# A change to a kernel

A Trainium2 kernel in Tile. Each change is traced through the code before it is run; then its result is given, and at the end why.

## The inputs

From the reference program:

~~~python
D_MODEL = 1024
BATCH = 1
SEQ = 256
DEPTH = 1
MLA_HEADS = 8
MLA_NOPE = 64
MLA_ROPE = 32
MLA_V = 64
Q_LORA = 256
KV_LORA = 128
ROPE_THETA = 10000.0
ATTN_Q_BLOCK = 128
MOBA_HEADS = 8
MOBA_HD = 64
MOBA_BLOCK = 256
MOBA_TOPK = 3
MOBA_Q_CHUNK = 16
D_FF = 2816
CONV_W = 3
MIX_W = MLA_HEADS * MLA_V + MOBA_HEADS * MOBA_HD
MOBA_W = MOBA_HEADS * MOBA_HD
IN_COLS = Q_LORA + KV_LORA + MLA_ROPE + 3 * MOBA_W
SPLITS = [Q_LORA, Q_LORA + KV_LORA, Q_LORA + KV_LORA + MLA_ROPE,
          Q_LORA + KV_LORA + MLA_ROPE + MOBA_W, Q_LORA + KV_LORA + MLA_ROPE + 2 * MOBA_W]
EPS = 1e-5
kernel_name = "hymba_mla_moba_deepnorm_convffn"
_first_inputs = setup_inputs
_narrow_inputs = setup_inputs
~~~

The reference program's inputs, by name, type and shape:

~~~text
x: float32 [1, 256, 1024]
w_in: float32 [1, 1024, 1952]
q_norm_g: float32 [1, 256]
w_uq: float32 [1, 256, 768]
kv_norm_g: float32 [1, 128]
w_ukv: float32 [1, 128, 1024]
w_o: float32 [1, 1024, 1024]
ln1_g: float32 [1, 1024]
ln1_b: float32 [1, 1024]
w_up: float32 [1, 1024, 5632]
conv_w: float32 [1, 3, 5632]
conv_b: float32 [1, 5632]
w_down: float32 [1, 2816, 1024]
ln2_g: float32 [1, 1024]
ln2_b: float32 [1, 1024]
~~~

## The kernel

This version passes the check below.

~~~python
from contextlib import ExitStack, nullcontext
import numpy as np
import concourse.bass as bass
import concourse.tile as tile
from concourse import mybir
from concourse._compat import with_exitstack
F32 = mybir.dt.float32
F32R = mybir.dt.float32r
AF = mybir.ActivationFunctionType
ALU = mybir.AluOpType
P = 128
S = 256
D = 1024
NT = S // P
KT = D // P
QL, KVL, RO, NOPE, VD, H = 256, 128, 32, 64, 64, 8
QKD = NOPE + RO
HD = 64
NC0 = QL + KVL + RO
FF = 2816
NF = FF // P
HALF = 512
EPS = 1e-5
ALPHA = 2.0 ** 0.25
NEG = -1.0e30
CH = 1024
C_CHUNKS = ((0, 1), (1, 2), (3, 2), (5, 2), (7, 1))
V_CHUNKS = ((0, 2), (2, 2), (4, 2), (6, 2))
TURN_AFTER = 4
LAG = 2
BEFORE = 2
A0, A4 = 2, 0
WARM = (6, 5)
WARM_NARROW = 3
HELD = 6
HALVES = ((0, 512), (512, 512))
COLS = ((HALVES, HALVES), (HALVES, ((0, 512), (512, 256), (768, 256))))
ATTW_BUFS = 2
FILL = (8000, 1500, 1500, 1700)
EARLY = 1
NARROW = 1
RES = 8
RAW_BUFS, HI_BUFS, LO_BUFS = 7, 7, 7
@with_exitstack
def layer_kernel(ctx: ExitStack, tc: tile.TileContext, a, out):
    nc = tc.nc
    const = ctx.enter_context(tc.tile_pool(name="const", bufs=1))
    raws = ctx.enter_context(tc.tile_pool(name="raws", bufs=RAW_BUFS))
    his = ctx.enter_context(tc.tile_pool(name="his", bufs=HI_BUFS))
    los = ctx.enter_context(tc.tile_pool(name="los", bufs=LO_BUFS))
    acts = ctx.enter_context(tc.tile_pool(name="acts", bufs=1))
    ps_acc = ctx.enter_context(tc.tile_pool(name="ps_acc", bufs=4, space=bass.MemoryType.PSUM))
    ps_wk = ctx.enter_context(tc.tile_pool(name="ps_wk", bufs=4, space=bass.MemoryType.PSUM))
    def acc_tile(name):
        return ps_acc.tile([P, HALF], F32, tag="acc", name=name)
    def wk_tile(name):
        return ps_wk.tile([P, HALF], F32, tag="wk", name=name)
    def row_tiles(name, i):
        tiles = {}
        for t in range(NT):
            for c, (o, n) in enumerate(COLS[i][t]):
                tiles[t, o] = wk_tile(f"{name}{t}{o}") if c == 2 else acc_tile(f"{name}{t}{o}")
        return tiles
    def load(src, n, name):
        raw = raws.tile([P, CH], F32, tag="raw", name="r_" + name)
        load.last = nc.sync.dma_start(raw[:, :n], src)
        return raw
    def split(raw, n, name, hi=None, lo=None, parts=1):
        if hi is None:
            hi = his.tile([P, CH], F32R, tag="hi", name="h_" + name)
            lo = los.tile([P, CH], F32R, tag="lo", name="l_" + name)
        for i in range(parts):
            c = slice(i * n // parts, (i + 1) * n // parts)
            nc.scalar.copy(hi[:, c], raw[:, c])
            nc.vector.tensor_sub(lo[:, c], raw[:, c], hi[:, c].bitcast(F32))
        return hi, lo
    def load_split(src, n, name, parts=1):
        return split(load(src, n, name), n, name, parts=parts)
    zero = const.tile([P, P], F32, name="zero")
    nc.vector.memset(zero, 0.0)
    def keep_warm(n, name, cols=P):
        warm = wk_tile(name)
        for _ in range(n):
            tc.keep_in_program_order(nc.tensor.matmul(warm[:, :cols], zero, zero[:, :cols], start=True, stop=True))
    keep_warm(WARM[0], "warm0")
    keep_warm(WARM_NARROW, "warm0n", P // 2)
    tabs = const.tile([P, 4], F32, name="tabs")
    def preload(func, i, after=None):
        with tc.issue_after(after.ins) if after else nullcontext():
            nc.scalar.activation(tabs[:, i:i + 1], zero[:, 0:1], func)
    preload(AF.Sqrt, 0)
    att = tc.tile_pool(name="att", bufs=1)
    att_pool = att.__enter__()
    w2 = tc.tile_pool(name="attw", bufs=ATTW_BUFS)
    attw = w2.__enter__()
    sm = tc.tile_pool(name="attsm", bufs=6)
    attsm = sm.__enter__()
    xraw = att_pool.tile([P, KT, S], F32, tag="m8b", name="xraw")
    x2 = acts.tile([P, KT, 2, S], F32R, tag="x", name="x2")
    xhi, xlo = x2[:, :, 0, :], x2[:, :, 1, :]
    wc = {}
    for k0, n in C_CHUNKS:
        ks = slice(k0, k0 + n)
        nc.sync.dma_start(xraw[:, ks, :], a["xT"][:, ks, :])
        wr = load(a["w_c"][:, k0 * NC0:(k0 + n) * NC0], n * NC0, f"wc{k0}")
        hi, lo = his.tile([P, CH], F32R, tag="hi", name=f"h_wc{k0}"), los.tile([P, CH], F32R, tag="lo", name=f"l_wc{k0}")
        for j in range(n):
            k, o = k0 + j, slice(j * NC0, (j + 1) * NC0)
            split(xraw[:, k, :], S, f"x{k}", xhi[:, k, :], xlo[:, k, :])
            split(wr[:, o], NC0, f"wc{k}", hi[:, o], lo[:, o])
            wc[k] = hi, lo, j * NC0
    dist = att_pool.tile([P, 3 * P], F32, name="dist")
    nc.gpsimd.iota(dist[:, 0:P], pattern=[[-1, P]], base=0, channel_multiplier=1,
                   allow_small_or_imprecise_dtypes=True)
    nc.gpsimd.iota(dist[:, P:], pattern=[[-1, 2 * P]], base=P, channel_multiplier=1,
                   allow_small_or_imprecise_dtypes=True)
    mask = att_pool.tile([P, 3 * P], F32, name="mask")
    nc.gpsimd.memset(mask, 0.0)
    for t in (mask, dist):
        fill = NEG if t is not dist else -NEG
        nc.gpsimd.affine_select(t[:, 0:P], t[:, 0:P], pattern=[[-1, P]], compare_op=ALU.is_ge,
                                fill=fill, base=0, channel_multiplier=1)
        nc.gpsimd.affine_select(t[:, P:], t[:, P:], pattern=[[-1, 2 * P]], compare_op=ALU.is_ge,
                                fill=fill, base=P, channel_multiplier=1)
    ident = const.tile([P, P], F32, name="ident")
    nc.gpsimd.memset(ident, 0.0)
    nc.gpsimd.affine_select(ident, ident, pattern=[[-1, P]], compare_op=ALU.not_equal, fill=1.0,
                            base=0, channel_multiplier=1)
    vecs = const.tile([P, 19], F32, name="vecs")
    nc.gpsimd.dma_start(vecs, a["vecs"])
    cw = const.tile([P, 2 * NF, 4], F32, name="cw")
    rt = const.tile([P, 2, NT, RO // 2], F32, name="rt")
    nc.gpsimd.dma_start(rt, a["rope"])
    qtab = const.tile([P, 2, S], F32, name="qtab")
    epsc = const.tile([P, 1], F32, name="epsc")
    nc.gpsimd.memset(epsc, EPS)
    qg, kvg = vecs[:, 0:2], vecs[:, 2:3]
    g1T, b1T = vecs[:, 3:11], vecs[:, 11:19]
    MSC = HD ** -0.5
    def alibi(h):
        tab = attw.tile([P, 3 * P], F32, tag="tab", name=f"tab{h}")
        slope = 2.0 ** (-8.0 * (h + 1) / H)
        nc.gpsimd.tensor_scalar(tab, dist, -slope / MSC, None, op0=ALU.mult)
        return tab
    pc = [acc_tile(f"pc{t}") for t in range(NT)]
    for k in range(KT):
        hi, lo, o = wc[k]
        for t in range(NT):
            tk = slice(t * P, (t + 1) * P)
            nc.tensor.matmul(pc[t][:, :NC0], xhi[:, k, tk], hi[:, o:o + NC0], start=(k == 0), stop=False)
            nc.tensor.matmul(pc[t][:, :NC0], xhi[:, k, tk], lo[:, o:o + NC0], start=False, stop=False)
            nc.tensor.matmul(pc[t][:, :NC0], xlo[:, k, tk], hi[:, o:o + NC0], start=False, stop=(k == KT - 1))
    kr = att_pool.tile([P, NT, RO], F32, name="kr")
    ccn = att_pool.tile([P, 2 * NT * (QL + KVL)], F32, tag="m8a", name="ccn")
    NCC = NT * (QL + KVL)
    cn = ccn[:, :NCC].rearrange("p (t c) -> p t c", t=NT)
    junk = att_pool.tile([P, QL + KVL], F32, name="junk")
    ss = att_pool.tile([P, NT, 2], F32, name="ss")
    for t in range(NT):
        nc.scalar.copy(kr[:, t, :], pc[t][:, QL + KVL:NC0])
        for j, (o, n) in enumerate(((0, QL), (QL, KVL))):
            nc.scalar.activation(junk[:, o:o + n], pc[t][:, o:o + n], AF.Square, accum_out=ss[:, t, j:j + 1])
            root = nc.scalar.activation(ss[:, t, j:j + 1], ss[:, t, j:j + 1], AF.Sqrt, bias=epsc, scale=1.0 / n)
            nc.vector.reciprocal(ss[:, t, j:j + 1], ss[:, t, j:j + 1])
            nc.vector.tensor_scalar(cn[:, t, o:o + n], pc[t][:, o:o + n], ss[:, t, j:j + 1], None, op0=ALU.mult)
    preload(AF.Exp, 1, after=root)
    hf = RO // 2
    k1, k2 = kr[:, :, :hf], kr[:, :, hf:]
    cos, sin = rt[:, 0], rt[:, 1]
    rtmp = att_pool.tile([P, 4, NT, hf], F32, name="rtmp")
    krr = att_pool.tile([P, NT, 1, RO], F32, name="krr")
    kr4 = att_pool.tile([P, NT, 4, RO], F32, name="kr4")
    for i, (u, v) in enumerate(((k1, cos), (k2, sin), (k1, sin), (k2, cos))):
        nc.gpsimd.tensor_tensor(rtmp[:, i], u, v, op=ALU.mult)
    nc.gpsimd.tensor_tensor(krr[:, :, 0, :hf], rtmp[:, 0], rtmp[:, 1], op=ALU.subtract)
    nc.gpsimd.tensor_tensor(krr[:, :, 0, hf:], rtmp[:, 2], rtmp[:, 3], op=ALU.add)
    nc.gpsimd.tensor_copy(kr4, krr.to_broadcast([P, NT, 4, RO]))
    v_a = att_pool.tile([P, NT, H // 2, 3, VD], F32, name="v_a")
    v_b = att_pool.tile([P, NT, H // 2, 3, VD], F32, name="v_b")
    for v in (v_a, v_b):
        nc.gpsimd.memset(v[:, :, :, 1, :], 0.0)
    NB = (QL + KVL) // P
    cT = ccn[:, NCC:].rearrange("p (b t) -> p b t", b=NB)
    chl = att_pool.tile([P, 2, NB, S], F32R, name="chl")
    chi, clo = chl[:, 0], chl[:, 1]
    def turn_latents():
        for b0 in range(0, NB, 2):
            pt = wk_tile(f"pct{b0}")
            for b in range(b0, min(b0 + 2, NB)):
                for t in range(NT):
                    o = (b - b0) * S + t * P
                    tc.keep_in_program_order(nc.tensor.transpose(pt[:, o:o + P], cn[:, t, b * P:(b + 1) * P], ident))
                g = qg[:, b:b + 1] if b < 2 else kvg
                nc.vector.tensor_scalar(cT[:, b, :], pt[:, (b - b0) * S:(b - b0 + 1) * S], g, None, op0=ALU.mult)
        nc.scalar.copy(chi, cT)
        nc.vector.tensor_sub(clo, cT, chi.bitcast(F32))
    pv = [acc_tile(f"pv{t}") for t in range(NT)]
    for k0, n in V_CHUNKS:
        hi, lo = load_split(a["w_v"][:, k0 * HALF:(k0 + n) * HALF], n * HALF, f"wv{k0}", parts=n)
        for k in range(k0, k0 + n):
            o = (k - k0) * HALF
            for t in range(NT):
                tk = slice(t * P, (t + 1) * P)
                for i, (st, mv) in enumerate(((xhi, hi), (xhi, lo), (xlo, hi))):
                    tc.keep_in_program_order(nc.tensor.matmul(pv[t], st[:, k, tk], mv[:, o:o + HALF],
                                                              start=(k == 0 and i == 0), stop=(k == KT - 1 and i == 2)))
            if k == TURN_AFTER:
                turn_latents()
    for t in range(NT):
        nc.scalar.copy(v_b[:, t, :, 0:3:2, :], pv[t].rearrange("p (h j c) -> p h j c", j=2, c=VD))
    with tc.issue_after(load.last.ins):
        nc.sync.dma_start(qtab, a["qtab"])
        nc.sync.dma_start(cw, a["cw"])
    qT = att_pool.tile([P, H, S], F32, tag="m8a", name="qT")
    kT = att_pool.tile([P, 2, H // 2, S], F32, tag="m8b", name="kT")
    uq = [load_split(a["w_uq"][k], H * P, f"wuq{k}") for k in range(2)]
    ukv = load_split(a["w_ukv"], CH, "wukv")
    def key_rows():
        pkr = wk_tile("pkr")
        for t in range(NT):
            nc.tensor.transpose(pkr[:, t * P:(t + 1) * P], kr4[:, t].rearrange("p r c -> p (r c)"), ident)
        ksb = att_pool.tile([P, 1, S], F32, name="ksb")
        nc.scalar.copy(ksb[:, 0, :], pkr[:, :S])
        for j, rows in enumerate((slice(NOPE, P), slice(0, NOPE))):
            nc.gpsimd.tensor_copy(kT[rows, j], ksb[rows].to_broadcast([NOPE, H // 2, S]))
    pinned = False
    def mm(*args, **kw):
        ins = nc.tensor.matmul(*args, **kw)
        return tc.keep_in_program_order(ins) if pinned else ins
    def gen_k(pr):
        hi, lo = ukv
        pk = acc_tile(f"pk{pr}")
        for i in range(2):
            ks = slice((pr + i) * P, (pr + i + 1) * P)
            o = pk[:, i * S:(i + 1) * S]
            mm(o, hi[:, ks], chi[:, 2, :], start=True, stop=False)
            yield S
            mm(o, lo[:, ks], chi[:, 2, :], start=False, stop=False)
            yield S
            mm(o, hi[:, ks], clo[:, 2, :], start=False, stop=True)
            yield S
        for j in range(2):
            rows = slice(j * NOPE, (j + 1) * NOPE)
            nc.scalar.copy(kT[rows, j, pr:pr + 2, :].rearrange("p h t -> p (h t)"), pk[rows, :])
    def gen_q(pr):
        pq = acc_tile(f"pq{pr}")
        for j in range(2):
            o = pq[:, j * S:(j + 1) * S]
            hs = slice((2 * pr + j) * P, (2 * pr + j + 1) * P)
            for k in range(2):
                hi, lo = uq[k]
                mm(o, hi[:, hs], chi[:, k, :], start=(k == 0), stop=False)
                yield S
                mm(o, lo[:, hs], chi[:, k, :], start=False, stop=False)
                yield S
                mm(o, hi[:, hs], clo[:, k, :], start=False, stop=(k == 1))
                yield S
        nc.vector.tensor_tensor(qT[:, 2 * pr:2 * pr + 2, :], pq.rearrange("p (h t) -> p h t", h=2), qtab, op=ALU.mult)
    def gen_va(t):
        tk = slice(t * P, (t + 1) * P)
        hi, lo = ukv
        pk = acc_tile(f"pva{t}")
        mm(pk, chi[:, 2, tk], hi[:, HALF:], start=True, stop=False)
        yield HALF
        mm(pk, chi[:, 2, tk], lo[:, HALF:], start=False, stop=False)
        yield HALF
        mm(pk, clo[:, 2, tk], hi[:, HALF:], start=False, stop=True)
        yield HALF
        nc.scalar.copy(v_a[:, t, :, 0:3:2, :], pk.rearrange("p (h j c) -> p h j c", j=2, c=VD))
    aThi = att_pool.tile([P, KT, S], F32R, name="aThi")
    aTlo = att_pool.tile([P, KT, S], F32R, name="aTlo")
    def softmax(psc, tab, scale, name):
        s = attw.tile([P, 3 * P], F32, tag="s", name="s" + name)
        st = attsm.tile([P, 8], F32, tag="st", name="st" + name)
        for j, sl in ((0, slice(0, P)), (1, slice(P, 3 * P))):
            nc.vector.tensor_tensor_reduce(s[:, sl], psc[:, sl], tab[:, sl], scale=-scale, scalar=3.0e38,
                                           op0=ALU.add, op1=ALU.min, accum_out=st[:, j:j + 1])
        for j, sl in ((0, slice(0, P)), (1, slice(P, 3 * P))):
            nc.scalar.activation(s[:, sl], s[:, sl], AF.Exp, bias=st[:, j:j + 1], scale=-1.0,
                                 accum_out=st[:, 4 + j:5 + j])
        nc.vector.reciprocal(st[:, 6:8], st[:, 4:6])
        p = attw.tile([P, 3 * P], F32, tag="p", name="p" + name)
        for j, sl in ((0, slice(0, P)), (1, slice(P, 3 * P))):
            nc.vector.tensor_scalar(p[:, sl], s[:, sl], st[:, 6 + j:7 + j], None, op0=ALU.mult)
        return p
    def finish_pair(po, i):
        nc.scalar.copy(aThi[:, i, :], po[:, :S])
        nc.vector.tensor_sub(aTlo[:, i, :], po[:, :S], aThi[:, i, :].bitcast(F32))
    qz = att_pool.tile([P, H, S], F32, name="qz")
    for j in range(2):
        nc.gpsimd.memset(qz[(1 - j) * HD:(2 - j) * HD, j::2, :], 0.0)
    kb = att_pool.tile([P, H // 2, S], F32, name="kb")
    po2 = wk_tile("po2").rearrange("p (b t) -> p b t", b=2)
    NP = H // 2
    class Head:
        def __init__(self, i):
            self.i, self.h, self.b = i, i % H, i >= H
            self.pr, self.j = self.h // 2, self.h % 2
            self.name = f"{'ab'[self.b]}{self.h}"
        def scores(self):
            pr, j = self.pr, self.j
            if self.b:
                q, k, tab, scale = qz[:, self.h, :], kb[:, pr, :], alibi(self.h), MSC
            else:
                q, k, tab, scale = qT[:, self.h, :], kT[:, j, pr, :], mask, QKD ** -0.5
            self.ps = wk_tile("sc" + self.name)
            mm(self.ps[:, 0:P], q[:, 0:P], k[:, 0:P], start=True, stop=True)
            mm(self.ps[:, P:3 * P], q[:, P:S], k, start=True, stop=True)
            self.p = softmax(self.ps, tab, scale, self.name)
        def transposes(self):
            for c in range(3):
                cs = slice(c * P, (c + 1) * P)
                tc.keep_in_program_order(nc.tensor.transpose(self.ps[:, cs], self.p[:, cs], ident))
            self.pT = attw.tile([P, 3 * P], F32, tag="pT", name="pT" + self.name)
            nc.scalar.copy(self.pT, self.ps[:, :3 * P])
        def values(self):
            v = v_b if self.b else v_a
            po = po2[:, self.pr % 2, :]
            v0, v1 = (v[:, t, self.pr, self.j:self.j + 2, :].rearrange("p j c -> p (j c)") for t in range(NT))
            mm(po[:, 0:S], v0, self.pT[:, 0:S], start=(self.j == 0), stop=False)
            mm(po[:, P:S], v1, self.pT[:, S:S + P], start=False, stop=(self.j == 1))
            if self.j == 1:
                finish_pair(po, self.pr + (NP if self.b else 0))
    def gen_qk(w, pr):
        hi, lo = load_split(a["w_qk"][w * 4 + pr], CH, f"wqk{w}{pr}")
        pp = acc_tile(f"pqk{w}{pr}")
        for k in range(KT):
            ks = slice(k * P, (k + 1) * P)
            for i, (wt, xt) in enumerate(((hi, xhi), (hi, xlo), (lo, xhi))):
                mm(pp[:, :S], wt[:, ks], xt[:, k, :], start=(k == 0 and i == 0), stop=(k == KT - 1 and i == 2))
                yield S
        if w:
            nc.scalar.copy(kb[:, pr, :], pp[:, :S])
        else:
            for j in range(2):
                rows = slice(j * HD, (j + 1) * HD)
                nc.scalar.copy(qz[rows, 2 * pr + j, :], pp[rows, :S])
    pm = {}
    wo = {}
    def gen_wo(k, t, cols=None):
        if not pm:
            pm.update(row_tiles("pm", 0))
        if k not in wo:
            wo[k] = load_split(a["w_o"][k], CH, f"wo{k}")
        hi, lo = wo[k]
        tk = slice(t * P, (t + 1) * P)
        for i, (st, mv) in enumerate(((aThi, hi), (aThi, lo), (aTlo, hi))):
            for o, n in cols or COLS[0][t]:
                mm(pm[t, o][:, :n], st[:, k, tk], mv[:, o:o + n],
                   start=(k == 0 and i == 0), stop=(k == KT - 1 and i == 2))
                yield n
    todo = [("q1", gen_q(1), 0)] + [(f"va{t}", gen_va(t), 0) for t in range(NT)] + [("k2", gen_k(2), 0)]
    todo += [(f"q{pr}", gen_q(pr), 0) for pr in (2, 3)]
    todo += [(f"qk{w}{pr}", gen_qk(w, pr), 0) for pr in range(NP) for w in range(2)][EARLY:]
    todo += [(f"wo{k}{t}", gen_wo(k, t), 2 * k + 2) for k in range(NP) for t in range(NT)]
    todo += [(f"wo{k}0", gen_wo(k, 0), 2 * k + 2) for k in range(NP, KT - 1)]
    done = set()
    over = 0
    def fill(rows=0, until=()):
        while todo and (rows > 0 or any(u not in done for u in until)):
            name, gen, after = todo[0]
            if after > over:
                return
            n = next(gen, None)
            if n is None:
                done.add(name)
                todo.pop(0)
            else:
                rows -= n
    def needs(i):
        pr = (i % H) // 2
        if i >= H:
            return [f"qk{w}{pr}" for w in range(2) if pr * 2 + w >= EARLY]
        return [f"q{pr}"] * (pr > 0) + ["k2"] * (pr > 1)
    def run(gen):
        for _ in gen:
            pass
    key_rows()
    run(gen_k(0))
    run(gen_q(0))
    for i in range(EARLY):
        run(gen_qk(i % 2, i // 2))
    pinned = True
    heads = [Head(i) for i in range(2 * H)]
    for i in range(2 * H + 2):
        if i < 2 * H:
            fill(until=needs(i))
            heads[i].scores()
            fill(FILL[0] if i == 0 else FILL[1])
        if 2 <= i:
            fill(until=["va0", "va1"])
            heads[i - 2].values()
            over = i - 1
            fill(FILL[2])
        if 1 <= i <= 2 * H:
            heads[i - 1].transposes()
            fill(FILL[3])
    fill(1 << 30)
    x_sb = att_pool.tile([P, NT, D], F32, tag="m8b", name="x_sb")
    for t in range(NT):
        nc.gpsimd.dma_start(x_sb[:, t, :], a["x"][:, t, :])
    late = [(k, 1, (grp,)) for grp in COLS[0][1] for k in range(NP, KT)]
    for k, t, cols in late[:2] + [(KT - 1, 0, None)] + late[2:]:
        run(gen_wo(k, t, cols))
    r = acts.tile([P, NT, D], F32, tag="r", name="r")
    x1 = acts.tile([P, KT, 2, S], F32R, tag="x", name="x1")
    x1hi, x1lo = x1[:, :, 0, :], x1[:, :, 1, :]
    lnst = acts.tile([P, 2, NT, 32], F32, tag="lnst", name="lnst")
    pin = tc.keep_in_program_order
    def ln_add(i, t, j, dst, res, acc):
        o, n = COLS[i][t][j]
        sl = slice(o, o + n)
        pin(nc.vector.scalar_tensor_tensor(dst[:, sl], res[:, sl], ALPHA, acc[t, o][:, :n], op0=ALU.mult, op1=ALU.add))
    def ln_part(i, t, j, src):
        w = min(n for _, n in COLS[i][t])
        o, n = COLS[i][t][j]
        for c in range(o // w, (o + n) // w):
            pin(nc.vector.bn_stats(lnst[:, i, t, c * 6:c * 6 + 6], src[:, c * w:(c + 1) * w]))
    def ln_root(i, t):
        st = lnst[:, i, t, :]
        c = D // min(n for _, n in COLS[i][t])
        pin(nc.vector.bn_aggr(st[:, 24:26], st[:, 0:c * 6].rearrange("p (c s) -> p c s", c=c)))
        pin(nc.scalar.activation(st[:, 26:27], st[:, 25:26], AF.Sqrt, bias=epsc))
    def ln_scale(i, t):
        st = lnst[:, i, t, :]
        pin(nc.vector.reciprocal(st[:, 26:27], st[:, 26:27]))
        return st[:, 24:25], st[:, 26:27], st[:, 27:28]
    def ln_shift(mu, rs, nm):
        pin(nc.vector.scalar_tensor_tensor(nm, mu, -1.0, rs, op0=ALU.mult, op1=ALU.mult))
    r0, r1 = r[:, 0, :], r[:, 1, :]
    halves = [slice(hf * HALF, (hf + 1) * HALF) for hf in range(2)]
    for hf in range(2):
        ln_add(0, 0, hf, r0, x_sb[:, 0, :], pm)
    for hf in range(2):
        ln_part(0, 0, hf, r0)
    ln_root(0, 0)
    ln_add(0, 1, 0, r1, x_sb[:, 1, :], pm)
    mu, rs, nm = ln_scale(0, 0)
    ln_shift(mu, rs, nm)
    for sl in halves:
        pin(nc.scalar.activation(r0[:, sl], r0[:, sl], AF.Identity, bias=nm, scale=rs))
    ln_part(0, 1, 0, r1)
    for j in range(1, len(COLS[0][1])):
        ln_add(0, 1, j, r1, x_sb[:, 1, :], pm)
        ln_part(0, 1, j, r1)
    class Turned:
        def __init__(self, t, k0, n, tile_fn):
            self.t, self.k0, self.n = t, k0, n
            self.ks, self.tk = slice(k0, k0 + n), slice(t * P, (t + 1) * P)
            self.ps = tile_fn(f"x1t{t}{k0}")
            self.x1T = attw.tile([P, n, P], F32, tag=f"x1T{t}", bufs=KT // n, name=f"x1T{t}{k0}")
            for i in range(n):
                c = slice((k0 + i) * P, (k0 + i + 1) * P)
                tc.keep_in_program_order(nc.tensor.transpose(self.ps[:, i * P:(i + 1) * P], r[:, t, c], ident))
        def affine(self, on_act, lo=0, hi=None):
            for i in range(self.n)[lo:hi]:
                k = self.k0 + i
                src, dst = self.ps[:, i * P:(i + 1) * P], self.x1T[:, i, :]
                if on_act:
                    pin(nc.scalar.activation(dst, src, AF.Identity, bias=b1T[:, k:k + 1], scale=g1T[:, k:k + 1]))
                else:
                    pin(nc.vector.tensor_scalar(dst, src, g1T[:, k:k + 1], b1T[:, k:k + 1],
                                                op0=ALU.mult, op1=ALU.add))
        def high(self):
            return pin(nc.scalar.copy(x1hi[:, self.ks, self.tk], self.x1T))
        def low(self, eng):
            return pin(eng.tensor_tensor(x1lo[:, self.ks, self.tk], self.x1T,
                                         x1hi[:, self.ks, self.tk].bitcast(F32), op=ALU.subtract))
    a0, a4 = Turned(0, 0, 4, wk_tile), Turned(0, 4, 4, wk_tile)
    keep_warm(WARM[1], "warm1")
    a0.affine(True, 0, A0)
    ln_root(0, 1)
    a0.affine(True, A0)
    a0.high()
    a0.low(nc.gpsimd)
    a4.affine(False, 0, A4)
    mu, rs, nm = ln_scale(0, 1)
    for sl in halves:
        pin(nc.vector.tensor_scalar(r1[:, sl], r1[:, sl], mu, rs, op0=ALU.subtract, op1=ALU.mult))
    tiles = [Turned(1, k0, 2, wk_tile if k0 < 4 else acc_tile) for k0 in range(0, KT, 2)]
    a4.affine(False, A4)
    tiles[0].affine(True)
    tiles[0].high()
    a4.high()
    a4.low(nc.gpsimd)
    for i in range(1, 4):
        tiles[i].affine(False)
        tiles[i - 1].low(nc.vector)
        last_a = tiles[i].high()
    last_v = tiles[3].low(nc.vector)
    sm.__exit__(None, None, None)
    w2.__exit__(None, None, None)
    att.__exit__(None, None, None)
    ff = ctx.enter_context(tc.tile_pool(name="ff", bufs=2))
    ff1 = ctx.enter_context(tc.tile_pool(name="ff1", bufs=1))
    lnv = ff1.tile([P, 4, D], F32, name="lnv")
    preload(AF.Silu, 3, after=last_a)
    pd = row_tiles("pd", 1)
    def late_split(raw, n, name, pin):
        if not pin:
            return split(raw, n, name)
        with tc.issue_after(last_a.ins), tc.issue_after(last_v.ins):
            return split(raw, n, name)
    def up(f, w):
        raw = load(a["w_up"][f, :, w, :], CH, f"wu{f}{w}")
        hi, lo = late_split(raw, CH, f"wu{f}{w}", pin=1 <= f <= 2 and (f, w) != (1, 0))
        ph = wk_tile(f"ph{f}{w}")
        if f < NARROW or (f, w) == (NF - 1, 1):
            for k in range(KT):
                ks = slice(k * P, (k + 1) * P)
                nc.tensor.matmul(ph[:, :S], hi[:, ks], x1hi[:, k, :], start=(k == 0), stop=False)
                nc.tensor.matmul(ph[:, :S], lo[:, ks], x1hi[:, k, :], start=False, stop=False)
            for k in range(KT):
                ks = slice(k * P, (k + 1) * P)
                nc.tensor.matmul(ph[:, :S], hi[:, ks], x1lo[:, k, :], start=False, stop=(k == KT - 1))
            h = ph[:, :S]
        else:
            for k in range(KT):
                ks = slice(k * P, (k + 1) * P)
                nc.tensor.matmul(ph, hi[:, ks], x1[:, k].rearrange("p i t -> p (i t)"), start=(k == 0), stop=False)
            for k in range(KT):
                ks = slice(k * P, (k + 1) * P)
                nc.tensor.matmul(ph[:, :S], lo[:, ks], x1hi[:, k, :], start=False, stop=(k == KT - 1))
            hb = ff.tile([P, S], F32, tag=f"hb{w}", name=f"hb{f}{w}")
            nc.scalar.copy(hb, ph[:, S:])
            h = ff.tile([P, S], F32, tag=f"h{w}", name=f"h{f}{w}")
            nc.vector.tensor_tensor(h, ph[:, :S], hb, op=ALU.add)
        c = cw[:, w * NF + f, :]
        hc = ff.tile([P, S], F32, tag=f"hc{w}", name=f"hc{f}{w}")
        nc.scalar.activation(hc, h, AF.Identity, bias=c[:, 3:4], scale=c[:, 2:3])
        for j in (1, 2):
            nc.vector.scalar_tensor_tensor(hc[:, j:S], h[:, 0:S - j], c[:, 2 - j:3 - j], hc[:, j:S],
                                           op0=ALU.mult, op1=ALU.add)
        return hc
    def gate(f):
        hg = up(f, 0)
        hu = up(f, 1)
        nc.scalar.activation(hg, hg, AF.Silu)
        gt = ff.tile([P, S], F32, tag="gt", name=f"gt{f}")
        nc.vector.tensor_tensor(gt, hg, hu, op=ALU.mult)
        ghi = ff.tile([P, S], F32R, tag="ghi", bufs=HELD + LAG, name=f"ghi{f}")
        glo = ff.tile([P, S], F32R, tag="glo", bufs=HELD + LAG, name=f"glo{f}")
        rounded = nc.scalar.copy(ghi, gt)
        if f == NF - 1:
            preload(AF.Sqrt, 2, after=rounded)
        nc.vector.tensor_sub(glo, gt, ghi.bitcast(F32))
        return ghi, glo
    in_order = False
    def down_step(f, t, g, w, cols=None):
        (ghi, glo), (hi, lo) = g, w
        tk = slice(t * P, (t + 1) * P)
        for i, (st, mv) in enumerate(((ghi, hi), (ghi, lo), (glo, hi))):
            for o, n in cols or COLS[1][t]:
                ins = nc.tensor.matmul(pd[t, o][:, :n], st[:, tk], mv[:, o:o + n],
                                 start=(f == 0 and i == 0), stop=(f == NF - 1 and i == 2))
                if in_order:
                    tc.keep_in_program_order(ins)
    held = {}
    def down(f, g):
        raw = load(a["w_down"][f], CH, f"wd{f}")
        if f < NF - HELD:
            w = late_split(raw, CH, f"wd{f}", pin=f < 2)
        else:
            w = split(raw, CH, f"wd{f}", *(ff1.tile([P, CH], F32R, name=f"{c}d{f}") for c in ("h", "l")))
        down_step(f, 0, g, w)
        if f < NF - HELD:
            down_step(f, 1, g, w)
        else:
            held[f] = (g, w)
    gates = {}
    for f in range(NF):
        gates[f] = gate(f)
        if f >= LAG:
            down(f - LAG, gates.pop(f - LAG))
        if f == 4:
            for i in range(4):
                nc.sync.dma_start(lnv[:, i, :], a["ln"][i:i + 1, :].to_broadcast([P, D]))
        if RES <= f < RES + 2 * NT:
            t, i = divmod(f - RES, 2)
            nc.vector.tensor_tensor(r[:, t, :], r[:, t, :], lnv[:, i, :], op=(ALU.mult, ALU.add)[i])
    in_order = True
    for f in range(NF - LAG, NF - 1):
        down(f, gates.pop(f))
    late = [(f, grp) for grp in COLS[1][1] for f in range(NF - HELD, NF)]
    def late_steps(n):
        for f, grp in late[:n]:
            down_step(f, 1, *held[f], cols=(grp,))
        del late[:n]
    late_steps(BEFORE)
    down(NF - 1, gates.pop(NF - 1))
    late_steps(len(late))
    def centre(y, sl, mu):
        pin(nc.vector.scalar_tensor_tensor(y[:, sl], y[:, sl], mu, lnv[:, 2, sl], op0=ALU.subtract, op1=ALU.mult))
    def scale(y, sl, rs):
        pin(nc.vector.scalar_tensor_tensor(y[:, sl], y[:, sl], rs, lnv[:, 3, sl], op0=ALU.mult, op1=ALU.add))
    def store(t, sl):
        nc.sync.dma_start(out[t * P:(t + 1) * P, sl], r[:, t, sl])
    for hf in range(2):
        ln_add(1, 0, hf, r0, r0, pd)
    for hf in range(2):
        ln_part(1, 0, hf, r0)
    ln_root(1, 0)
    ln_add(1, 1, 0, r1, r1, pd)
    mu, rs, nm = ln_scale(1, 0)
    ln_shift(mu, rs, nm)
    sl = halves[1]
    nc.scalar.activation(r0[:, sl], r0[:, sl], AF.Identity, bias=nm, scale=rs)
    nc.gpsimd.tensor_tensor(r0[:, sl], r0[:, sl], lnv[:, 2, sl], op=ALU.mult)
    nc.gpsimd.tensor_tensor(r0[:, sl], r0[:, sl], lnv[:, 3, sl], op=ALU.add)
    store(0, sl)
    centre(r0, halves[0], mu)
    ln_part(1, 1, 0, r1)
    scale(r0, halves[0], rs)
    store(0, halves[0])
    for j in range(1, len(COLS[1][1])):
        ln_add(1, 1, j, r1, r1, pd)
        ln_part(1, 1, j, r1)
    ln_root(1, 1)
    mu = lnst[:, 1, 1, 24:25]
    centre(r1, halves[0], mu)
    _, rs, _ = ln_scale(1, 1)
    scale(r1, halves[0], rs)
    store(1, halves[0])
    centre(r1, halves[1], mu)
    for sl in (slice(HALF, HALF + S), slice(HALF + S, D)):
        scale(r1, sl, rs)
        store(1, sl)
def _layout(x, w_in, q_norm_g, w_uq, kv_norm_g, w_ukv, w_o, ln1_g, ln1_b,
            w_up, conv_w, conv_b, w_down, ln2_g, ln2_b):
    c = np.ascontiguousarray
    f = lambda v: np.asarray(v, np.float32)
    x, wi = f(x)[0], f(w_in)[0]
    arr = {}
    arr["x"] = c(x.reshape(NT, P, D).transpose(1, 0, 2))
    arr["xT"] = c(x.T.reshape(KT, P, S).transpose(1, 0, 2))
    tok = lambda w: c(w.reshape(KT, P, w.shape[1]).transpose(1, 0, 2).reshape(P, -1))
    arr["w_c"] = tok(wi[:, :NC0])
    arr["w_v"] = tok(wi[:, NC0 + 2 * H * HD:])
    wqk = wi[:, NC0:NC0 + 2 * H * HD]
    arr["w_qk"] = c(wqk.reshape(KT, P, 8, P).transpose(2, 1, 0, 3).reshape(8, P, CH))
    wq = f(w_uq)[0].reshape(2, P, H, QKD)
    hr = RO // 2
    nope, rot = wq[..., :NOPE], wq[..., list(range(NOPE, QKD)) + list(range(NOPE + hr, QKD)) + list(range(NOPE, NOPE + hr))]
    even, odd = np.concatenate([nope, rot], -1), np.concatenate([rot, nope], -1)
    arr["w_uq"] = c(np.stack([even[:, :, 0::2], odd[:, :, 1::2]], 3).reshape(2, P, H * P))
    wk = f(w_ukv)[0].reshape(KVL, H, NOPE + VD)
    arr["w_ukv"] = c(np.concatenate([wk[:, :, :NOPE].reshape(KVL, -1), wk[:, :, NOPE:].reshape(KVL, -1)], 1))
    arr["w_o"] = c(f(w_o)[0].reshape(KT, P, D))
    arr["w_up"] = c(f(w_up)[0].reshape(KT, P, 2, NF, P).transpose(3, 1, 2, 0, 4).reshape(NF, P, 2, CH))
    arr["w_down"] = c(f(w_down)[0].reshape(NF, P, D))
    col = lambda v: f(v)[0].reshape(-1, P).T
    arr["vecs"] = c(np.concatenate([col(q_norm_g), col(kv_norm_g), col(ln1_g), col(ln1_b)], 1))
    arr["cw"] = c(np.concatenate([f(conv_w)[0], f(conv_b)[0][None]], 0).reshape(4, 2 * NF, P).transpose(2, 1, 0))
    arr["ln"] = c(np.stack([f(ln1_g)[0], f(ln1_b)[0], f(ln2_g)[0], f(ln2_b)[0]]))
    hf = RO // 2
    inv = (np.float32(10000.0) ** (-np.arange(hf, dtype=np.float32) / np.float32(hf))).astype(np.float32)
    ang = np.arange(S, dtype=np.float32)[:, None] * inv[None, :]
    cs = np.stack([np.cos(ang), np.sin(ang)]).astype(np.float32)
    cosT, sinT = cs[0].T, cs[1].T
    rows = np.concatenate([cosT, cosT, -sinT, sinT])
    ones = np.ones((NOPE, S), np.float32)
    arr["qtab"] = c(np.stack([np.concatenate([ones, rows]), np.concatenate([rows, ones])], 1))
    arr["rope"] = c(cs.reshape(2, NT, P, hf).transpose(2, 0, 1, 3))
    return arr
def kernel(**inputs):
    import concourse.bacc as bacc
    from concourse.bass_utils import run_bass_kernel_spmd
    arrays = _layout(**inputs)
    nc = bacc.Bacc("TRN2", target_bir_lowering=False, num_devices=1)
    args = {n: nc.dram_tensor(f"in_{n}", v.shape, F32, kind="ExternalInput").ap() for n, v in arrays.items()}
    out = nc.dram_tensor("out_0", (S, D), F32, kind="ExternalOutput").ap()
    with tile.TileContext(nc) as tc:
        layer_kernel(tc, args, out)
    r = run_bass_kernel_spmd(nc, [{f"in_{n}": v for n, v in arrays.items()}], core_ids=[0])
    return np.asarray(r.results[0]["out_0"]).reshape(1, S, D)
~~~

## The check

Each version is built for the chip and then run in the instruction-level simulator with its race detector on. The run must end, and the outputs must be finite and agree with the reference within bounds. A version can fail by a data race, a semaphore race, a deadlock, NaN or inf, wrong values, a read of memory that it has not written, or a refusal by the build. The simulator fills memory that was never written with NaN and refuses most reads of bytes that still belong to an earlier tile. Tile gives a tile its slot at its first write; tiles of one tag take their slots in the order in which the code first writes them, while other ready work may be reordered; a deadlock over slots is found when the kernel is built. The race detector takes semaphore waits and drains, with what follows from them, as order. Queue order serves between TensorE's matmuls and transposes, except in the row-tile case below; on another engine it does not order a compute instruction's write after an earlier compute instruction's read, whatever the distance. It also counts as data races, when nothing orders them, two engines on one PSUM bank and 32-partition quadrant, reads included; two matmuls from different row tiles of one tiling mode into one bank and quadrant; and two Pool instructions in which different Q7 cores both read or both write the same 16 partitions, the cores being counted from each operand's start partition. A wait on an engine's compute instruction covers its earlier compute instructions. Most reads of SBUF or PSUM bytes last written under another tensor's name are refused, padding included.

## Change 1, to the kernel above

~~~diff
--- before.py
+++ after.py
@@ -29,16 +29,17 @@
 TURN_AFTER = 4
 LAG = 2
 BEFORE = 2
+KEPT = 1
+TURN = (8, 1)
 A0, A4 = 2, 0
-WARM = (6, 5)
+WARM = (6,)
 WARM_NARROW = 3
 HELD = 6
 HALVES = ((0, 512), (512, 512))
 COLS = ((HALVES, HALVES), (HALVES, ((0, 512), (512, 256), (768, 256))))
 ATTW_BUFS = 2
-FILL = (8000, 1500, 1500, 1700)
+FILL = (8000, 1250, 1250, 1400)
 EARLY = 1
-NARROW = 1
 RES = 8
 RAW_BUFS, HI_BUFS, LO_BUFS = 7, 7, 7
 @with_exitstack
@@ -352,8 +353,8 @@
     todo = [("q1", gen_q(1), 0)] + [(f"va{t}", gen_va(t), 0) for t in range(NT)] + [("k2", gen_k(2), 0)]
     todo += [(f"q{pr}", gen_q(pr), 0) for pr in (2, 3)]
     todo += [(f"qk{w}{pr}", gen_qk(w, pr), 0) for pr in range(NP) for w in range(2)][EARLY:]
-    todo += [(f"wo{k}{t}", gen_wo(k, t), 2 * k + 2) for k in range(NP) for t in range(NT)]
-    todo += [(f"wo{k}0", gen_wo(k, 0), 2 * k + 2) for k in range(NP, KT - 1)]
+    todo += [(f"wo{k}{t}", gen_wo(k, t), 2 * k + 2) for k in range(KEPT) for t in range(NT)]
+    todo += [(f"wo{k}0", gen_wo(k, 0), 2 * k + 2) for k in range(KEPT, KT - 1)]
     done = set()
     over = 0
     def fill(rows=0, until=()):
@@ -399,9 +400,15 @@
     x_sb = att_pool.tile([P, NT, D], F32, tag="m8b", name="x_sb")
     for t in range(NT):
         nc.gpsimd.dma_start(x_sb[:, t, :], a["x"][:, t, :])
-    late = [(k, 1, (grp,)) for grp in COLS[0][1] for k in range(NP, KT)]
-    for k, t, cols in late[:2] + [(KT - 1, 0, None)] + late[2:]:
-        run(gen_wo(k, t, cols))
+    late = [(k, 1, (grp,)) for k in range(KEPT, NP) for grp in COLS[0][1]]
+    late += [(k, 1, (grp,)) for grp in COLS[0][1] for k in range(NP, KT)]
+    def late_rows(n):
+        for k, t, cols in late[:n]:
+            run(gen_wo(k, t, cols))
+        del late[:n]
+    late_rows(2)
+    run(gen_wo(KT - 1, 0))
+    late_rows(TURN[0])
     r = acts.tile([P, NT, D], F32, tag="r", name="r")
     x1 = acts.tile([P, KT, 2, S], F32R, tag="x", name="x1")
     x1hi, x1lo = x1[:, :, 0, :], x1[:, :, 1, :]
@@ -440,9 +447,6 @@
     for sl in halves:
         pin(nc.scalar.activation(r0[:, sl], r0[:, sl], AF.Identity, bias=nm, scale=rs))
     ln_part(0, 1, 0, r1)
-    for j in range(1, len(COLS[0][1])):
-        ln_add(0, 1, j, r1, x_sb[:, 1, :], pm)
-        ln_part(0, 1, j, r1)
     class Turned:
         def __init__(self, t, k0, n, tile_fn):
             self.t, self.k0, self.n = t, k0, n
@@ -466,28 +470,53 @@
         def low(self, eng):
             return pin(eng.tensor_tensor(x1lo[:, self.ks, self.tk], self.x1T,
                                          x1hi[:, self.ks, self.tk].bitcast(F32), op=ALU.subtract))
-    a0, a4 = Turned(0, 0, 4, wk_tile), Turned(0, 4, 4, wk_tile)
-    keep_warm(WARM[1], "warm1")
-    a0.affine(True, 0, A0)
-    ln_root(0, 1)
-    a0.affine(True, A0)
+    a0 = Turned(0, 0, 4, wk_tile)
+    late_rows(TURN[1])
+    a4 = Turned(0, 4, 4, wk_tile)
+    late_rows(len(late))
+    a0.affine(True)
     a0.high()
     a0.low(nc.gpsimd)
-    a4.affine(False, 0, A4)
+    a4.affine(False)
+    a4.high()
+    a4.low(nc.vector)
+    for j in range(1, len(COLS[0][1])):
+        ln_add(0, 1, j, r1, x_sb[:, 1, :], pm)
+        ln_part(0, 1, j, r1)
+    ln_root(0, 1)
     mu, rs, nm = ln_scale(0, 1)
     for sl in halves:
         pin(nc.vector.tensor_scalar(r1[:, sl], r1[:, sl], mu, rs, op0=ALU.subtract, op1=ALU.mult))
-    tiles = [Turned(1, k0, 2, wk_tile if k0 < 4 else acc_tile) for k0 in range(0, KT, 2)]
-    a4.affine(False, A4)
+    w_first = [load_split(a["w_up"][0, :, w, :], CH, f"wu0{w}") for w in range(2)]
+    ph_first = [wk_tile(f"ph0{w}") for w in range(2)]
+    def first_high(w, t):
+        tk = slice(t * P, (t + 1) * P)
+        o = ph_first[w].rearrange("p (i t) -> p i t", i=2)
+        for k in range(KT):
+            ks = slice(k * P, (k + 1) * P)
+            pin(nc.tensor.matmul(o[:, :, tk], w_first[w][0][:, ks], x1[:, k, :, tk], start=(k == 0), stop=False))
+    def first_low(w, t):
+        tk = slice(t * P, (t + 1) * P)
+        for k in range(KT):
+            ks = slice(k * P, (k + 1) * P)
+            pin(nc.tensor.matmul(ph_first[w][:, tk], w_first[w][1][:, ks], x1hi[:, k, tk], start=False, stop=(k == KT - 1)))
+    first_high(0, 0)
+    first_low(0, 0)
+    first_high(1, 0)
+    tiles = [Turned(1, k0, 2, acc_tile) for k0 in (0, 2)]
+    first_low(1, 0)
+    tiles += [Turned(1, k0, 2, acc_tile) for k0 in (4, 6)]
     tiles[0].affine(True)
     tiles[0].high()
-    a4.high()
-    a4.low(nc.gpsimd)
     for i in range(1, 4):
         tiles[i].affine(False)
         tiles[i - 1].low(nc.vector)
         last_a = tiles[i].high()
     last_v = tiles[3].low(nc.vector)
+    first_high(0, 1)
+    first_low(0, 1)
+    first_high(1, 1)
+    first_low(1, 1)
     sm.__exit__(None, None, None)
     w2.__exit__(None, None, None)
     att.__exit__(None, None, None)
@@ -502,10 +531,11 @@
         with tc.issue_after(last_a.ins), tc.issue_after(last_v.ins):
             return split(raw, n, name)
     def up(f, w):
-        raw = load(a["w_up"][f, :, w, :], CH, f"wu{f}{w}")
-        hi, lo = late_split(raw, CH, f"wu{f}{w}", pin=1 <= f <= 2 and (f, w) != (1, 0))
-        ph = wk_tile(f"ph{f}{w}")
-        if f < NARROW or (f, w) == (NF - 1, 1):
+        ph = ph_first[w] if f == 0 else wk_tile(f"ph{f}{w}")
+        if f:
+            raw = load(a["w_up"][f, :, w, :], CH, f"wu{f}{w}")
+            hi, lo = late_split(raw, CH, f"wu{f}{w}", pin=1 <= f <= 2 and (f, w) != (1, 0))
+        if (f, w) == (NF - 1, 1):
             for k in range(KT):
                 ks = slice(k * P, (k + 1) * P)
                 nc.tensor.matmul(ph[:, :S], hi[:, ks], x1hi[:, k, :], start=(k == 0), stop=False)
@@ -513,14 +543,16 @@
             for k in range(KT):
                 ks = slice(k * P, (k + 1) * P)
                 nc.tensor.matmul(ph[:, :S], hi[:, ks], x1lo[:, k, :], start=False, stop=(k == KT - 1))
-            h = ph[:, :S]
-        else:
+        elif f:
             for k in range(KT):
                 ks = slice(k * P, (k + 1) * P)
                 nc.tensor.matmul(ph, hi[:, ks], x1[:, k].rearrange("p i t -> p (i t)"), start=(k == 0), stop=False)
             for k in range(KT):
                 ks = slice(k * P, (k + 1) * P)
                 nc.tensor.matmul(ph[:, :S], lo[:, ks], x1hi[:, k, :], start=False, stop=(k == KT - 1))
+        if (f, w) == (NF - 1, 1):
+            h = ph[:, :S]
+        else:
             hb = ff.tile([P, S], F32, tag=f"hb{w}", name=f"hb{f}{w}")
             nc.scalar.copy(hb, ph[:, S:])
             h = ff.tile([P, S], F32, tag=f"h{w}", name=f"h{f}{w}")
~~~

### Trace

1. The diff, hunk by hunk.
- Constants: `KEPT = 1` and `TURN = (8, 1)` are new, `WARM` loses its second entry, `FILL` shrinks and `NARROW` goes.
- `todo`: row tile t=1 of w_o is queued only for k=0; t=0 covers k=0..6.
- Tail of w_o: `late` is rebuilt and consumed by `late_rows`. It touches banks pm[1,0] and pm[1,512], and tags `hi`/`lo` for longer.
- LayerNorm: ln_add/ln_part of the second half of t=1 moves down.
- Turned section: `warm1` goes, a4 is closed earlier, `w_first` and `ph_first` are new, tiles for t=1 all take `acc`, and the f=0 up matmuls are done here in token halves.
- `up`: f=0 takes `ph_first[w]` and the two-half add.

2. Names. `NARROW` was read only in `up`, where the test is now `(f, w) == (NF - 1, 1)`. `WARM[1]` was read only in the deleted `keep_warm` line. `late_rows` closes over `late`, later rebound to the down list, but every call to it precedes that rebinding. `del late[:n]` does not rebind. `pin` is assigned before `Turned`. At f=0, `up` skips the loads, so `hi` and `lo` are unset, and `elif f` means nothing reads them. Nothing is undefined.

3. Is every (k, t, half) of w_o added exactly once? For t=0, todo gives k=0..6 and `run(gen_wo(KT - 1, 0))` gives k=7. For t=1, todo gives k=0. `late` is (1,g0),(1,g1),(2,g0),(2,g1),(3,g0),(3,g1), then g0 with k=4..7, then g1 with k=4..7: 14 entries. `late_rows(2)` takes k=1. `late_rows(8)` takes k=2,3 on both halves and g0 k=4..7, so pm[1,0] receives its k=7 before `ln_add(0, 1, 0, ...)`. `late_rows(1)` takes (4,g1), and the last call takes k=5,6,7 of g1 before `ln_add(0, 1, 1, ...)`. The start stays with k=0, first into each bank, and each pm half is its own bank. Complete.

4. Does the gate still hold? `wo60` has after=14; `over = i - 1` reaches 14 at i=15, after `heads[13].values()` wrote aThi pair 6. k=7 and all of `late` run after the head loop. In `fill(until=needs(i))` the needed q, k and qk entries all precede the wo entries, so an early return on `after > over` cannot leave them undone. A smaller FILL only moves work to later `fill` calls.

5. Tags `hi`/`lo`, 7 slots each. wo1, wo2 and wo3 now live until `late`. At wo7's first write, live tiles are wo1..wo6: six, because wo0 ended with `wo01`. wo7 makes seven, which just fits. The next tile is wu00, which needs one freed: wo1's last readers are the first two `late` entries, pinned on TensorE before wo7's matmuls. wu01 needs wo2, freed inside `late_rows(8)`. wu00 is first read on TensorE by `first_high(0, 0)`, after all of these. `raw` is freed by each split, so its 7 slots bind less. The count is tight, but each wait points back in program order.

6. Tag `acc`, 4 slots, all held by pm. The four t=1 Turned tiles need four. pm[0,*] ends at ln_add(0,0,*), pm[1,0] at ln_add(0,1,0), pm[1,512] at ln_add(0,1,1). Those depend on w_o matmuls earlier in the pinned TensorE order. The four acc tiles of pd follow once the affines have read Turned's. Tag `wk`, 4 slots: after attention, po2 and the sc tiles are dead. a0, a4, ph00, ph01 take four; ph10 takes a0's, read by then. pd[1,768] is first written in `down(0)`, after ph21, as before. No slot cycle.

7. Can the pinned orders wait on each other? TensorE: a0 transposes, (4,g1), a4 transposes, the remaining g1, first_high(0,0), first_low(0,0), first_high(1,0), tiles 0 and 2, first_low(1,0), tiles 4 and 6, then the t=1 parts. VectorE: a4.affine, a4.low, ln_add(0,1,1), bn steps, reciprocal, the r1 scaling, tiles. ScalarE: a0.affine, a0.high, a4.high, Sqrt, tiles[0]. a4.affine needs only a4's transposes; a4.high needs the affine; a4.low needs the high. first_high(0,0) needs a0.low from gpsimd and a4.low, both upstream. Tile 0's transposes need r1, whose chain needs g1 k=7, earlier on TensorE. Each cross-engine edge runs forward in program order. The unpinned splits of `w_first` can slip in earlier.

8. Written bits in ph_first, the most delicate point. `o[:, :, tk]` for t=0 addresses columns 0..127 and 256..383. `start` at k=0 clears the whole bank and overwrites those; k=1..7 accumulate; `first_low` adds to 0..127, whose bits are set. For t=1, k=0 clears the whole bank again. The Trainium skill's PSUM page says bits are cleared, not data, and that two groups open at once in the same bank × quadrant cannot both use `first_mm`. Is the t=0 group still open? For w=0, `first_low(0, 0)` comes before `first_high(0, 1)`; for w=1, `first_low(1, 0)` also precedes `first_high(1, 1)`. All are pinned. No later matmul touches the t=0 columns, so the data survives. t=1 then writes 128..255 and 384..511, and its low part adds to 128..255. The Turned transposes in between lie in other banks.

9. Columns 256..383 never get a `stop`. The PSUM page says last_mm has no observable effect on hardware, so on the chip the next start in that bank reads nothing from it.

10. Values of f=0. Columns 0..255 hold hi·xhi + lo·xhi; columns 256..511 hold hi·xlo. `hb` copies the second half, and `h` adds it with only one PSUM input. That equals the former three products. x1[:, k, :, tk] for t=0 is filled by a0 (k 0..3) and a4 (k 4..7), hi and lo; for t=1 by tiles[0..3].high, the three `tiles[i - 1].low` and `last_v`. All bytes are written under name x1 before use.

11. Operand legality. The new moving operand is [128, 2, 128] F32R, and the output has the same shape inside one 2 KiB bank: 256 columns. Later dims step along the partition, as the SBUF page requires. first_low moves 128 F32R columns, narrower than elsewhere; the Trainium skill gives no minimum that forbids it. The strided output sets bits only on its columns.

12. Engines in one bank. ph_first is read only in `up(0, w)`, after all its matmuls. pm[1,512] is still being written while VectorE reads pm[1,0], but those are different banks. a4.low moving from gpsimd to vector reads SBUF only. Tile orders the remaining readers of x1T and x1hi. The ff tiles hb0/h0 take existing tags, so no space grows; att closes with first_* using only acts, his, los and PSUM.

13. Weighing. The closest places are the exact seven hi/lo slots, closed by wo0 ending at `wo01` and wo1 at `late_rows(2)`, and the second `start` in each ph_first bank, closed by the pinned `first_low(w, 0)` before `first_high(w, 1)`. The residual doubt is a builder rule on the strided, narrow F32R matmuls. The forecast is that the version passes.

Verdict before the run: it passes the check (chance of passing: 85 in 100).

### Result

The version passed the check.

## Why change 1 passed

A near version deadlocked:

~~~text
DeadlockException: Deadlock detected!
Tile h_wo7_1205 (needed by I-1207, InstTensorCopy from kernel.py::74) is waiting for a slot of tag 'hi' of pool 'his' (bufs=7); all of that tag's slots are held by h_wo0_1046, h_wo1_1067, h_wo2_1096, h_wo3_1128, h_wo4_1149, h_wo5_1168, h_wo6_1184.
Tile r_wd0_1590 (needed by I-1591, InstDMACopy from kernel.py::66) is waiting for a slot of tag 'raw' of pool 'raws' (bufs=7); all of that tag's slots are held by r_wo7_1203, r_wu00_1303, r_wu01_1309, r_wu10_1453, r_wu11_1484, r_wu20_1522, r_wu21_1553.
If the tiles on a line above must be live at the same time, raise bufs= for their tag or give some of them another tag.
[cut]
~~~

From that version to this one:

~~~diff
--- before.py
+++ after.py
@@ -30,4 +30,5 @@
 LAG = 2
 BEFORE = 2
+KEPT = 1
 TURN = (8, 1)
 A0, A4 = 2, 0
@@ -353,5 +354,6 @@
     todo += [(f"q{pr}", gen_q(pr), 0) for pr in (2, 3)]
     todo += [(f"qk{w}{pr}", gen_qk(w, pr), 0) for pr in range(NP) for w in range(2)][EARLY:]
-    todo += [(f"wo{k}0", gen_wo(k, 0), 2 * k + 2) for k in range(KT - 1)]
+    todo += [(f"wo{k}{t}", gen_wo(k, t), 2 * k + 2) for k in range(KEPT) for t in range(NT)]
+    todo += [(f"wo{k}0", gen_wo(k, 0), 2 * k + 2) for k in range(KEPT, KT - 1)]
     done = set()
     over = 0
@@ -399,5 +401,6 @@
     for t in range(NT):
         nc.gpsimd.dma_start(x_sb[:, t, :], a["x"][:, t, :])
-    late = [(k, 1, (grp,)) for grp in COLS[0][1] for k in range(KT)]
+    late = [(k, 1, (grp,)) for k in range(KEPT, NP) for grp in COLS[0][1]]
+    late += [(k, 1, (grp,)) for grp in COLS[0][1] for k in range(NP, KT)]
     def late_rows(n):
         for k, t, cols in late[:n]:
@@ -477,5 +480,5 @@
     a4.affine(False)
     a4.high()
-    a4.low(nc.gpsimd)
+    a4.low(nc.vector)
     for j in range(1, len(COLS[0][1])):
         ln_add(0, 1, j, r1, x_sb[:, 1, :], pm)
@@ -492,5 +495,5 @@
         for k in range(KT):
             ks = slice(k * P, (k + 1) * P)
-            pin(nc.tensor.matmul(o[:, :, tk], w_first[w][0][:, ks], x1[:, k, :, tk], start=(k == 0 and t == 0), stop=False))
+            pin(nc.tensor.matmul(o[:, :, tk], w_first[w][0][:, ks], x1[:, k, :, tk], start=(k == 0), stop=False))
     def first_low(w, t):
         tk = slice(t * P, (t + 1) * P)
~~~

The narrow place is tag `hi`, and `lo` with it: 7 slots each. A w_o tile keeps its slot until its last reader, and the readers are pinned on TensorE in program order. `run(gen_wo(KT - 1, 0))` first writes wo7 while later `late` entries still need older tiles.

Here `for k in range(KEPT) for t in range(NT)` finishes wo0 inside `todo`. The list `for k in range(KEPT, NP) for grp in COLS[0][1]` then makes `late_rows(2)` both halves of k=1. At wo7, at most wo1..wo6 are held, six, so wo7 is the seventh. wu00 takes wo1's slot, and wu01 takes wo2's after `late_rows(8)`.

In the near version `todo` read only row tile 0, and `late` ran `for grp in COLS[0][1] for k in range(KT)`. Its first two entries read only the first half of wo0 and wo1, so no tile was finished. The message lists `h_wo0_1046` to `h_wo6_1184` as holding all seven while `h_wo7_1205` waits. Their remaining reads are pinned behind wo7's matmuls: a cycle. The `raw` line, headed by `r_wo7_1203`, is likely a consequence.

The rule comes from the message and the code. The earlier kernel had wo0..wo3 finished in `todo`.

The trace in hindsight. The forecast was right. Step 5 decided it, with the list of entries in step 3: six live tiles plus wo7 make seven, and wo1 ends in `late_rows(2)`. Step 9 is incomplete, since columns 384..511 get no `stop` either. The result settles the doubt of step 13, about the matmuls of step 11, for the build and simulator: the F32R matmuls with the strided F32 output and with the 128-column moving operand were accepted. It also shows that the second `start` in each ph_first bank from step 8 gave correct values there. Chip behaviour is not run.

To carry over. When a change defers readers of rotating weight tiles, count at each first write how many earlier tiles still have a reader pinned later in program order, and compare with `bufs`.
